# A change to a kernel

A Trainium2 kernel in raw Bass. Each change is traced through the code before it is run; then its result is given, and at the end why.

## The inputs

From the reference program:

~~~python
D_MODEL = 1024
BATCH = 1
SEQ = 256
DEPTH = 1
SB_WIDTH = D_MODEL // 2
SB_HEAD_DIM = 64
SB_HEADS = SB_WIDTH // SB_HEAD_DIM
SB_BLOCK = 128
HGRN_WIDTH = D_MODEL // 2
HGRN_HEAD_DIM = 128
HGRN_HEADS = HGRN_WIDTH // HGRN_HEAD_DIM
HGRN_CHUNK = 64
N_EXPERTS = 32
TOP_K = 4
D_FF = D_MODEL
SWIGLU_ALPHA = 1.702
SWIGLU_LIMIT = 7.0
EXPERT_BLOCK = 128
DEEPNORM_ALPHA = (2 * DEPTH) ** 0.25
DEEPNORM_BETA = (8 * DEPTH) ** -0.25
LN_EPS = 1e-5
RMS_EPS = 1e-6
IN_SPLITS = (SB_WIDTH, SB_WIDTH, SB_WIDTH, HGRN_WIDTH, HGRN_WIDTH, HGRN_WIDTH, HGRN_WIDTH, D_MODEL, D_MODEL)
IN_WIDTH = sum(IN_SPLITS)
D_CONV = D_MODEL
CONV_A_WIDTH = 3
EXPAND = 2
D_INNER = EXPAND * D_MODEL
HEAD_DIM = 64
N_HEADS = D_INNER // HEAD_DIM
N_GROUPS = 4
D_STATE = 128
SSD_CONV_WIDTH = 4
CHUNK = 128
D_XBC = D_INNER + 2 * N_GROUPS * D_STATE
D_FF_2 = 2816
FFN_CONV_WIDTH = 3
N_IN = 2 * D_MODEL + 3 * D_CONV + D_INNER + D_XBC + N_HEADS
EPS = 1e-5
DT_MIN = 1e-3
DT_MAX = 1e-1
def setup_inputs(seed=0):
    out = dict(first_inputs(seed))
    for name, value in second_inputs(seed + 1).items():
        if name != "x":
            out[name + "_2"] = value
    return out
def setup_inputs(seed=0):
    import zlib
    import numpy as np
    out = dict(_drawn_inputs(seed))
    spreads = {}
    factors = {'hgrn_lb_logits': 8.0,
     'hgrn_norm_g': 4.742,
     'router_b': 4.801,
     'expert_b_up': 8.0,
     'expert_b_down': 8.0,
     'ssd_conv_b_2': 4.252,
     'd_skip_2': 8.0,
     'ssd_norm_w_2': 5.812,
     'norm_ffn_w_2': 4.445,
     'ffn_conv_b_2': 6.36,
     'final_norm_w_2': 2.781}
    for name, (base, spread) in spreads.items():
        noise = np.random.default_rng([zlib.crc32(name.encode()), seed]).standard_normal(out[name].shape)
        drawn = base * np.exp(spread * noise) if base else spread * noise
        out[name] = __import__('jax').numpy.asarray(drawn.astype(out[name].dtype))
    for name, factor in factors.items():
        out[name] = (out[name] * factor).astype(out[name].dtype)
    return out
~~~

## The kernel

This version passes the check below. Parts that the changes do not touch are left out, as marked.

~~~python
from collections import namedtuple
from contextlib import ExitStack
import numpy as np
import concourse.bass as bass
from concourse import mybir
from concourse.alu_op_type import AluOpType as ALU
FP32 = mybir.dt.float32
F32R = mybir.dt.float32r
INT32 = mybir.dt.int32
ACT = mybir.ActivationFunctionType
LOG_EXP = "natural_log_exp_and_others"
AX = mybir.AxisListType
P = 128
T = 256
TT = T // P
D = 1024
KD = D // P
COLS = 256
# ... lines 19 to 32 left out
SHARED = ["identity", "strict_upper", "causal", "strict_lower", "ones", "mean512", "stack_iota"]
MIXER1 = ["neg_tri", "neg_diag", "neg_ones", "mean128"] + [f"level{h}" for h in HALVES]
def shape_constants():
    a, b = np.arange(P)[:, None], np.arange(P)[None, :]
    c = {
        "identity": a == b,
# ... lines 39 to 57 left out
        self.eng, self.sem, self.n = eng, sem, 0
# ... lines 59 to 62 left out
    def wait(self, n=None):
        self.eng.wait_ge(self.sem, self.n if n is None else n)
class Stream:
# ... lines 66 to 82 left out
    def lo(self, dve, q, s, size):
# ... lines 84 to 89 left out
class FrontStream:
# ... lines 91 to 110 left out
    def lo(self, dve, n):
# ... lines 112 to 121 left out
def features_out(pe, bank, w, x, j, kt, first=True, last=True, wait_k=None):
# ... lines 123 to 142 left out
class LayerNorm:
    def __init__(self, dve, own, h, stats, mv, var_ready, rstd_ready, g, b, h_ready):
        self.dve, self.own, self.h, self.stats, self.mv = dve, own, h, stats, mv
        self.var_ready, self.rstd_ready, self.g, self.b, self.h_ready = var_ready, rstd_ready, g, b, h_ready
# ... lines 147 to 159 left out
    def scale(self, t):
        self.own.wait()
        self.dve.wait_ge(self.rstd_ready, t + 1)
        self.dve.scalar_tensor_tensor(out=self.h[:, t, :], in0=self.h[:, t, :], scalar=self.mv[:, t, 3:4], in1=self.b,
                                      op0=ALU.mult, op1=ALU.add).then_inc(self.h_ready, 1)
def inverse_root(act, own, dst, tmp, src, scale, bias, signal):
    own.add(act.activation(tmp, src, ACT.Ln, scale=scale, bias=bias))
    own.wait()
    act.activation(dst, tmp, ACT.Exp, scale=-0.5).then_inc(signal, 1)
def mixer1(nc, A, s, out_dbg=None):
    with ExitStack() as ctx:
        def sb(name, shape, dt=FP32):
            return ctx.enter_context(nc.sbuf_tensor(name, shape, dt))
        sems = []
        def sem(name):
            sems.append(nc.alloc_semaphore(name))
            return sems[-1]
# ... lines 177 to 201 left out
        def C(name):
            return s.con[:, SHARED.index(name), :] if name in SHARED else con1[:, MIXER1.index(name), :]
# ... lines 204 to 239 left out
        var_ready, ln_rstd, h_ready, ht_mm, ht_out, lg_mm = (sem(n) for n in (
            "var_ready", "ln_rstd", "h_ready", "ht_mm", "ht_out", "lg_mm"))
# ... lines 242 to 257 left out
        s.alpha_identity, s.gate_t, s.g_ready, s.first_h_ready = alpha_identity, gate_t, g_ready, h_ready
# ... lines 259 to 261 left out
        def split_lo(dve, n):
            if n < N_UNITS:
                st.lo(dve, n)
        def load_slot(sp, n, src, kt, cols):
            st.load(sp, n, src, kt, cols, gemms_after[n - st.SLOTS] if n >= st.SLOTS else None)
        def sync(sp):
# ... lines 268 to 328 left out
            sp.wait_ge(h_ready, 2)
# ... lines 330 to 456 left out
        def vector(dve):
# ... lines 458 to 466 left out
            dve.tensor_scalar(alpha_identity[:, :], C("identity"), DEEPNORM_ALPHA, None, op0=ALU.mult).then_inc(alpha_ready, 1)
# ... lines 468 to 478 left out
            diag = lambda name: C(name).unsqueeze(1).unsqueeze(1).to_broadcast([P, 4, 2, P])
# ... lines 480 to 498 left out
            dve.tensor_copy(s.rows[0:16, 0, :].rearrange("p (a c) -> p a c", a=2),
                            s.dskip[0:16, :].unsqueeze(2).to_broadcast([16, 2, 64])).then_inc(rows_zero, 1)
# ... lines 501 to 543 left out
            def exponent_args(j):
                if j == 0:
                    last = hb[:, :, P - 1:P].to_broadcast([P, 4, P])
                    dve.tensor_tensor(E4[:, :, 0:P], last, hb[:, :, 0:P], ALU.subtract).then_inc(e_args, 1)
                    dve.tensor_copy(E4[:, :, P:T], hb[:, :, P:T]).then_inc(e_args, 1)
                else:
                    h = HALVES[j - 1]
                    (b0, b1), (e0, e1) = halves(b_f, h), halves(E, h)
                    ref = b0[:, :, h - 1:h].to_broadcast([P, 512 // h, h])
# ... lines 553 to 559 left out
            for j in range(10):
# ... lines 561 to 582 left out
                if 2 <= j:
                    m = j - 1
                    name = f"level{HALVES[m - 1]}" if m < 8 else "identity"
                    mask = C(name).unsqueeze(1).to_broadcast([P, 4, P])
                    places_of = C(name).bitcast(INT32).unsqueeze(1).unsqueeze(1).to_broadcast([P, 2, 2, P])
                    dve.wait_ge(lv_mm, m + 1)
                    for c in range(2):
                        src = s.bank[(2 if m % 2 else 4) + c][:, :].rearrange("p (b t) -> p b t", b=4)
                        if m == 1:
                            for hh in range(2):
                                ins = dve.tensor_tensor(score[:, 2 * c + hh, 0:3:2, :], src[:, 2 * hh:2 * hh + 2, :], mask[:, 0:2, :], ALU.mult)
                                if hh:
# ... lines 595 to 631 left out
            norm = LayerNorm(dve, own, s.h, stats, mv, var_ready, ln_rstd, ln_g, ln_b, h_ready)
# ... lines 633 to 713 left out
        def tensor(pe):
            pe.wait_ge(identity_loaded, 16)
            for t in range(TT):
                pe.wait_ge(x_loaded[t], 16)
                for k in range(KD):
                    c, i = k // 2, 2 * (k % 2) + t
                    m = pe.transpose(s.bank[2 + c][:, P * i:P * i + P], s.h[:, t, k * P:k * P + P], C("identity"))
# ... lines 721 to 733 left out
            def z_products(g):
                pe.wait_ge(evacuated[0], 2)
                pe.wait_ge(evacuated[1], 2)
                for hh in range(4):
                    h = 4 * g + hh
                    r = slice(64 * (h % 2), 64 * (h % 2) + 64)
                    if g:
                        pe.wait_ge(w_sum, hh + 1)
                    pe.matmul(s.bank[2 + hh][:, 0:256], lhsT=k_t[r, h // 2, 0:P], rhs=q_t[r, h // 2, :], start=True, stop=True)
                    pe.matmul(s.bank[2 + hh][:, 256:384], lhsT=k_t[r, h // 2, P:T], rhs=q_t[r, h // 2, P:T], start=True, stop=True).then_inc(z_mm, 1)
            def tri_products(g):
# ... lines 745 to 749 left out
                for hh in range(4):
                    bank = s.bank[2 + hh]
                    pe.matmul(bank[:, 0:128], lhsT=C("neg_tri"), rhs=spl[:, hh, 0, :], start=True, stop=True)
                    pe.matmul(bank[:, 128:256], lhsT=C("neg_tri"), rhs=spl[:, hh, 1, :], start=True, stop=False)
                    pe.matmul(bank[:, 128:256], lhsT=C("neg_ones"), rhs=spl[:, hh, 2, :], start=False, stop=True)
                    pe.matmul(bank[:, 256:384], lhsT=C("neg_tri"), rhs=spl[:, hh, 2, :], start=True, stop=True).then_inc(tri_mm, 1)
            def pv(g):
# ... lines 757 to 761 left out
                for hh in range(4):
                    h = 4 * g + hh
                    r, c = slice(64 * (h % 2), 64 * (h % 2) + 64), T * (hh // 2)
                    v = v_tok[:, :, 64 * h:64 * h + 64]
                    w = z[:, hh, :, :].rearrange("p b t -> p (b t)")
# ... lines 767 to 769 left out
            def first_gemm():
                hi, lo = st.w(0, KD, COLS)
                for t in range(TT):
                    c, out = slice(t * P, t * P + P), s.bank[0][:, T * t:T * t + T]
                    for w, x in ((hi, x_hi), (hi, x_lo), (lo, x_hi)):
                        for k in range(KD):
# ... lines 776 to 781 left out
                            if t == 0 and w is lo and k % 4 == 0:
                                pe.wait_ge((first_lo, st.lo_done)[k // 4], 1)
                            m = pe.matmul(out, lhsT=w[:, k, c], rhs=x[:, k, :], start=(w is hi and x is x_hi and k == 0), stop=(w is lo and k == KD - 1))
# ... lines 785 to 793 left out
            for i in range(3):
                pe.transpose(s.bank[6][:, P * i:P * i + P], s.rows[:, i, :], C("identity")).then_inc(tr_done, 1)
# ... lines 796 to 806 left out
            def router_bias_rows():
# ... lines 808 to 810 left out
                for k in range(KD):
                    m = pe.matmul(s.bank[6][:, 0:N_EXPERTS], lhsT=s.col("ln1_b", k).to_broadcast([P, P]), rhs=rw[:, k, :], start=(k == 0), stop=(k == KD - 1))
# ... lines 813 to 868 left out
            for gk in range(4):
                m = pe.transpose(s.bank[4][:, P * gk:P * gk + P], s.bias_rows[:, gk:512:4], C("identity"))
# ... lines 871 to 891 left out
            def keep_clock(n, bank):
                for i in range(n):
                    pe.matmul(s.bank[bank][:, 0:256], lhsT=C("identity"), rhs=s.con[:, 1:3, :].rearrange("p n c -> p (n c)"), start=True, stop=True)
            def turned_rows(t):
                pe.wait_ge(centred, t + 1)
                for c in range(2 * t, 2 * t + 2):
                    for i in range(4):
                        k = 4 * (c % 2) + i
                        m = pe.transpose(s.bank[HT_BANK[c]][:, P * i:P * i + P], s.h[:, t, k * P:k * P + P], C("identity"))
# ... lines 901 to 913 left out
            pe.wait_ge(h_ready, 1)
# ... lines 915 to 924 left out
            pe.wait_ge(h_ready, 2)
            s.residual_row(pe, 1, 0)
        return Programs(sync, gpsimd, scalar, vector, tensor), sems
def experts(nc, A, s):
    UNITS = EXPERT_UNITS
    DVE_STEPS = 5 + 2 * 2
    with ExitStack() as ctx:
        def sb(name, shape, dt=FP32):
            return ctx.enter_context(nc.sbuf_tensor(name, shape, dt))
        sems = []
        def sem(name):
            sems.append(nc.alloc_semaphore(name))
            return sems[-1]
# ... lines 938 to 962 left out
        h_ready = s.h_ready
        C = lambda name: s.con[:, SHARED.index(name), :]
# ... lines 965 to 1055 left out
        def vector_steps(dve, steps):
# ... lines 1057 to 1060 left out
            def scaled_one_hot(t):
                return dve.tensor_scalar(scaled[:, t, :, :], iota.unsqueeze(1).to_broadcast([P, 2, SLOTS]), step_cols[:, 1, t:t + 1],
# ... lines 1063 to 1081 left out
            def step(i, last=False):
                base = i * DVE_STEPS
                one_hots(i, base, last)
                dve.wait_ge(bias_now_ready, i + 1)
                for b in range(2):
                    both = pre[:, b, :, :, :]
                    dve.wait_ge(turned, i * 2 + b + 1)
                    dve.tensor_tensor(both.rearrange("p g k n -> p (g k) n").rearrange("p a (h n) -> p a h n", h=2),
                                      TB[b][:, :].rearrange("p (a h n) -> p a h n", a=4, h=2),
                                      bias_now[:, :, 2 * b:2 * b + 2].unsqueeze(3).to_broadcast([P, 4, 2, SLOTS]), ALU.add).then_inc(bank_t_read, 1)
                    dve.wait_ge(bank_t_read, i * 2 + b + 1)
                    glu, lin = pre[:, b, :, 0, :], pre[:, b, :, 1, :]
                    dve.tensor_scalar(glu, glu, 7.0, None, op0=ALU.min).then_inc(glu_ready, 1)
                    dve.tensor_scalar(lin, lin, 7.0, -7.0, op0=ALU.min, op1=ALU.max).then_inc(dve_own, 1)
                for b in range(2):
                    glu, lin = pre[:, b, :, 0, :], pre[:, b, :, 1, :]
                    g = tanh[:, b, :, :]
                    dve.wait_ge(tanh_ready, i * 2 + b + 1)
                    dve.scalar_tensor_tensor(out=g, in0=g, scalar=1.0, in1=glu, op0=ALU.add, op1=ALU.mult).then_inc(dve_own, 1)
                    dve.wait_ge(dve_own, base + (3 if last else 5) + 2 + b + 1)
                    dve.scalar_tensor_tensor(out=act_t[:, b, :, :, :].rearrange("p g h n -> p g (h n)"), in0=lin, scalar=1.0, in1=g,
                                             op0=ALU.add, op1=ALU.mult).then_inc(act_ready, 1)
                if not last:
                    bias_copy(i + 1).then_inc(bias_now_ready, 1)
# ... lines 1106 to 1117 left out
        def vector(dve):
            vector_steps(dve, None)
            own = Count(dve, ln_own)
            norm = LayerNorm(dve, own, s.h, stats, mv, var_ready, ln_rstd, ln_gb[:, 0, :], ln_gb[:, 1, :], h_ready)
# ... lines 1122 to 1130 left out
        def tensor_steps(pe, first):
# ... lines 1132 to 1145 left out
            def turn_gather(i):
                pe.wait_ge(rows_out, i)
                for q in range(4):
                    first = 256 * (q // 2) + q % 2
                    m = pe.transpose(TB[0][:, P * q:P * q + P], g_rows[:, first:256 * (q // 2) + 256:2], C("identity"))
                m.then_inc(gather_turned, 1)
            def turn_scatter():
                for t in range(TT):
                    m = pe.transpose(TB[1][:, P * t:P * t + P], scaled[:, t, :, :].rearrange("p a n -> p (a n)"), C("identity"))
# ... lines 1155 to 1176 left out
            def turn(b):
                for gk in range(4):
                    m = pe.transpose(TB[b][:, P * gk:P * gk + P], up_rows[:, b, gk:512:4], C("identity"))
# ... lines 1180 to 1188 left out
            def turn_gates():
                pe.wait_ge(s.g_ready, 2)
                for t in range(TT):
                    m = pe.transpose(U[1][0:N_EXPERTS, P * t:P * t + P], s.gate[:, t, :], C("identity"))
# ... lines 1193 to 1257 left out
                    step(0, r)
            else:
                n = n_steps(pe)
                early, last = early_round(pe), last_round(pe)
                with pe.Fori(1, early) as q:
                    for r in range(ROUND):
                        step(q, r)
                for r in range(ROUND):
                    step(early, r, False, 1)
                for r in range(ROUND):
                    step(last, r, r == ROUND - 1, 2)
                pe.wait_ge(y_out, n + 1)
                pe.wait_ge(scatter_out, n)
                for t in range(TT):
                    scatter_rows(t).then_inc(scattered, 1)
        def first_tensor(pe):
            tensor_steps(pe, True)
        def tensor(pe):
            tensor_steps(pe, False)
        return Programs(first_sync, first_gpsimd, first_scalar, first_vector, first_tensor), Programs(sync, gpsimd, scalar, vector, tensor)
def mixer2(nc, A, s):
    XBC_TAPS, A_TAPS, N_HEADS, N_GROUPS = 4, 3, 32, 4
    with ExitStack() as ctx:
        def sb(name, shape, dt=FP32):
            return ctx.enter_context(nc.sbuf_tensor(name, shape, dt))
        sems = []
        def sem(name):
            sems.append(nc.alloc_semaphore(name))
            return sems[-1]
        u_hi, u_lo = sb("u_hi", [P, KD, T], F32R), sb("u_lo", [P, KD, T], F32R)
        ya_hi, ya_lo = sb("ya_hi", [P, KD, T], F32R), sb("ya_lo", [P, KD, T], F32R)
        bcv = sb("b_c_v", [P, 24, T])
        xbc = sb("x_b_c", [P, 24, T])
        with nc.sbuf_tensor("w_dt_hi", [P, KD, N_HEADS], F32R) as w_dt_hi, nc.sbuf_tensor("w_dt_lo", [P, KD, N_HEADS], F32R) as w_dt_lo:
            pass
        zt = sb("z", [P, 16, T])
        dt_heads = zt[0:N_HEADS, 8, :]
        gates = sb("gates_2", [P, 16, T])
        x_tok = bcv[:, 8:24, :].rearrange("p a t -> p (a t)").rearrange("p (t f) -> p t f", t=TT)
        decay = bcv[:, 0:6, :].rearrange("p a t -> p (a t)").rearrange("p (r h b) -> p r h b", r=2, h=2)
        squares = [bcv[:, 6:8, :].rearrange("p a t -> p (a t)"), sb("squares", [P, 2 * T])[:, :]]
        cbm = xbc[:, 16:22, :].rearrange("p a t -> p (a t)").rearrange("p (g n) -> p g n", g=4)
        mv = sb("rms_mv", [P, TT, 3])
        w_dt, dt_bias, a_col = sb("w_dt", [P, KD, N_HEADS]), sb("dt_bias", [P, N_HEADS]), sb("a_log", [P, N_HEADS])
# ... lines 1302 to 1309 stand in the diff
        diag = rstd
        diag = diag[:, :].rearrange("p (t c) -> p t c", t=TT)
        squares_of_h = zt[:, 4:8, :].rearrange("p a t -> p (a t)")
        st = s.back
        evac_sem = [sem(f"m3_evac{i}") for i in range(4)]
        (par_loaded, half_ready, r_ready, diag_ready, ut_mm, ut_hi, ut_lo, dt_mm, dt_raw, dt_ready, acum_mm,
         shift_ready, act_own, dve_own, pool_own) = (sem("m3_" + n) for n in (
            "par_loaded", "half_ready", "r_ready", "diag_ready", "ut_mm", "ut_hi", "ut_lo", "dt_mm", "dt_raw", "dt_ready",
            "acum_mm", "shift_ready", "act_own", "dve_own", "pool_own"))
        tap_done, xbc_ready, cv_ready, conv_a, ya_ready, ya_hi_done, ya_done = (sem("m3_" + n) for n in (
            "tap_done", "xbc_ready", "cv_ready", "conv_a", "ya_ready", "ya_hi_done", "ya_done"))
        (cb_mm, cbm_ready, xt_mm, xtok_ready, row_mm, decay_ready, m_ready, y_mm, y_ready, z_tanh, gated, squared,
         ms_mm, rstd_ready, normed, y_hi, y_done) = (sem("m3_" + n) for n in (
# ... lines 1323 to 1329 stand in the diff
        cols = [2048 + COLS * c for c in range(12)] + [7168 + COLS * c for c in range(12)] + [COLS * c for c in range(4)]
        W_IN = {n: c for n, c in zip(range(28), cols)}
        W_IN.update({32 + c: 5120 + COLS * c for c in range(8)})
        W_IN.update({40 + c: 1024 + COLS * c for c in range(4)})
        S_OUT = [(c, kh) for kh in range(2) for c in range(4)]
        O_OUT = [(c, kh) for c in range(2) for kh in range(2)]
        N_UNITS = 56
        bank_seq = [(n, n % 3) for n in range(44)]
        bank_seq += [(48 + c, c) for c in range(4)]
        bank_of, use_of = {}, {}
        seen = [0, 0, 0, 0]
        for n, b in bank_seq:
            bank_of[n], use_of[n] = b, seen[b]
            seen[b] += 1
        for n in range(44, 48):
            bank_of[n], use_of[n] = bank_of[n + 4], use_of[n + 4]
        def split_hi(act, n):
            st.hi(act, n // 3, n % 3, KD * COLS, n - 2 if n >= 3 else None)
        def split_lo(dve, n):
            st.lo(dve, n // 3, n % 3, KD * COLS)
        def pair(t, c):
            return t[:, 2 * c:2 * c + 2, :].rearrange("p a t -> p (a t)")
        def load_step_widths(sp):
            sp.dma_start(w_dt[:, :, :], A["w_in_2"][0].rearrange("(k p) n -> p k n", p=P)[:, :, 10240:10272]).then_inc(par_loaded, 16)
            sp.dma_start(dt_bias[:, :], A["dt_bias_2"][0].partition_broadcast(P)).then_inc(par_loaded, 16)
            sp.dma_start(a_col[:, :], A["a_log_2"][0].partition_broadcast(P)).then_inc(par_loaded, 16)
        s.load_step_widths = load_step_widths
        def sync(sp):
            w_in = A["w_in_2"][0].rearrange("(k p) n -> p k n", p=P)
            def unit(n):
                if n in W_IN:
                    return w_in[:, :, W_IN[n]:W_IN[n] + COLS]
                if n < 32:
                    return A["w_a_out_2"][0].rearrange("(k p) n -> p k n", p=P)[:, :, COLS * (n - 28):COLS * (n - 27)]
                if n < 52:
                    cb, kh = S_OUT[n - 44]
                    return A["w_s_out_2"][0].rearrange("(a k p) n -> a p k n", p=P, k=KD)[kh, :, :, COLS * cb:COLS * cb + COLS]
                c, kh = O_OUT[n - 52]
                return A["w_o_2"][0].rearrange("(k p) n -> p k n", p=P)[:, 4 * kh:4 * kh + 4, 512 * c:512 * c + 512]
            for n in range(3, 52):
                st.load(sp, n // 3, n % 3, unit(n), KD, COLS)
# ... lines 1371 to 1376 stand in the diff
            for j in range(4):
                c = pair(bcv, 4 + j)
                pool.tensor_tensor(c, c, pair(bcv, 8 + j), ALU.mult).then_inc(cv_ready, 1)
            for j in range(4):
                pool.wait_ge(conv_a, j + 1)
                pool.wait_ge(cv_ready, 4)
                pool.tensor_tensor(pair(bcv, j), pair(bcv, j), pair(bcv, 8 + j), ALU.mult).then_inc(ya_ready, 1)
            for g in range(N_GROUPS):
                y = xbc[:, 4 * g:4 * g + 4, :].rearrange("p a t -> p (a t)")
                pool.wait_ge(y_ready, 4 * g + 4)
                pool.wait_ge(evac_sem[(33 + 2 * g) % 3], use_of[33 + 2 * g] + 1)
                pool.wait_ge(evac_sem[(32 + 2 * g) % 3], use_of[32 + 2 * g] + 1)
                pool.tensor_tensor(y, y, zt[:, 4 * g:4 * g + 4, :].rearrange("p a t -> p (a t)"), ALU.mult).then_inc(gated, 1)
                if g < N_GROUPS - 1:
                    pool.wait_ge(squared, 2 * g + 2)
                    pool.tensor_tensor(squares[0], squares[0], squares[1], ALU.add).then_inc(squares_added, 1)
                pool.wait_ge(rstd_ready, g + 1)
                pool.wait_ge(gated, g + 1)
                pool.tensor_tensor(xbc[:, 4 * g:4 * g + 4, :], xbc[:, 4 * g:4 * g + 4, :],
                                   rstd[:, :].unsqueeze(1).to_broadcast([P, 4, T]), ALU.mult).then_inc(normed, 1)
        def scalar(act):
            own = Count(act, act_own)
            split_hi(act, 1)
            act.wait_ge(par_loaded, 48)
            act.activation(w_dt_hi[:, :, :], w_dt[:, :, :], ACT.Copy).then_inc(w_dt_split, 1)
            for t in range(TT):
                act.wait_ge(s.h_ready, t + 1)
                own.add(act.activation(squares_of_h, s.h[:, t, :], ACT.Square, accum_out=mv[:, t, 0:1]))
                own.wait()
                inverse_root(act, own, mv[:, t, 2:3], mv[:, t, 1:2], mv[:, t, 0:1], 1.0 / D, s.eps_ln, r_ready)
                act.wait_ge(r_ready, t + 1)
                act.activation(diag[:, t, :], C("identity"), ACT.Copy, scale=mv[:, t, 2:3]).then_inc(diag_ready, 1)
            for k in range(KD):
                act.wait_ge(ut_mm, k // 2 + 1)
                act.activation(u_hi[:, k, :], s.bank[3 + k // 2][:, T * (k % 2):T * (k % 2) + T], ACT.Copy, scale=s.col("norm_mix_w_2", k)).then_inc(ut_hi, 1)
            split_hi(act, 2)
            act.wait_ge(dt_heads_mm, 1)
            act.activation(dt_heads, s.bank[7][0:N_HEADS, P:P + T], ACT.Copy).then_inc(dt_copied, 1)
            act.preload_act_table_set(LOG_EXP)
            act.wait_ge(dt_raw, 1)
            own.add(act.activation(dt_tmp[:, :, :], dt[:, :, :], ACT.Abs))
            own.wait()
            own.add(act.activation(dt_tmp[:, :, :], dt_tmp[:, :, :], ACT.Exp, scale=-1.0))
# ... lines 1420 to 1443 left out
            def decays(p):
# ... lines 1445 to 1447 left out
                for hh in range(2):
                    h, row = 2 * p + hh, s.bank[3 + p % 2][:, T * hh:T * hh + T]
                    for b, c in ((0, slice(0, P)), (1, slice(P, T)), (2, slice(P, T))):
                        own.add(act.activation(decay[:, p % 2, hh, P * b:P * b + P], row[:, c], ACT.Relu, scale=-1.0,
                                               bias=shift[:, b, h:h + 1]))
                own.wait()
                both = decay[:, p % 2, :, :].rearrange("p h b -> p (h b)")
                act.activation(both, both, ACT.Exp, scale=-1.0).then_inc(decay_ready, 1)
            def group_squares(g):
                act.wait_ge(gated, g + 1)
                for c in range(2):
                    act.activation(squares[c], pair(xbc, 2 * g + c), ACT.Square, scale=0.5).then_inc(squared, 1)
            def group_rstd(g):
                act.preload_act_table_set(LOG_EXP)
                act.wait_ge(ms_mm, g + 1)
                if g:
                    act.wait_ge(normed, g)
                own.add(act.activation(rstd[:, :], s.bank[7][:, 0:T], ACT.Ln, bias=s.eps_ln))
                own.wait()
                act.activation(rstd[:, :], rstd[:, :], ACT.Exp, scale=-0.5).then_inc(rstd_ready, 1)
            def group_hi(g):
                act.wait_ge(normed, g + 1)
                if g == 2:
                    act.wait_ge(st.gemm_done, 44)
                dst = ya_hi if g < 2 else u_hi
                for i in range(4):
                    act.activation(dst[:, 4 * (g % 2) + i, :], xbc[:, 4 * g + i, :], ACT.Copy,
                                   scale=half_w[:, 4 * g + i:4 * g + i + 1]).then_inc(y_hi, 1)
            for n in range(24, 44):
                if n == 28:
                    decays(0)
                if 28 <= n < 43:
                    decays(n - 27)
                if n < 28:
                    evac(n, pair(gates, n - 24), ACT.Tanh, 0.5)
                elif n < 32:
                    act.wait_ge(st.gemm_done, n + 1)
                elif n < 40:
                    evac(n, pair(zt, n - 32), ACT.Tanh, 0.5, z_tanh)
                else:
                    evac(n, pair(gates, n - 36), ACT.Tanh, 0.5)
                split_hi(act, n + 3)
                if n == 24:
                    act.wait_ge(acum_mm, 1)
# ... lines 1492 to 1498 stand in the diff
                    if n == at + 1:
                        group_rstd(g)
                    if n == at + 2 and g < 2:
                        group_hi(g)
            group_squares(3)
            group_hi(2)
            split_hi(act, 47)
            group_rstd(3)
            group_hi(3)
            for n in range(45, 55):
                if n < 51:
                    split_hi(act, n + 3)
                if 48 <= n < 52:
                    act.wait_ge(merged, n - 47)
                    act.activation(pair(ya_hi, n - 48), pair(gates, n - 44), ACT.Copy, scale=0.5).then_inc(merged_hi, 1)
                if n >= 51:
                    split_hi(act, n + 3)
        def vector(dve):
            own = Count(dve, dve_own)
            step = own.add
            split_lo(dve, 0)
            step(dve.tensor_scalar(half_w[:, :], s.colrange("ssd_norm_w_2", 0, 16), 0.5, None, op0=ALU.mult))
            dve.wait_ge(w_dt_split, 1)
            dve.tensor_tensor(w_dt_lo[:, :, :], w_dt[:, :, :], w_dt_hi[:, :, :].bitcast(FP32), ALU.subtract).then_inc(w_dt_split, 1)
            for k in range(KD):
                dve.wait_ge(ut_hi, 2 * (k // 2) + 2)
                dve.scalar_tensor_tensor(out=u_lo[:, k, :], in0=s.bank[3 + k // 2][:, T * (k % 2):T * (k % 2) + T], scalar=s.col("norm_mix_w_2", k),
                                         in1=u_hi[:, k, :].bitcast(FP32), op0=ALU.mult, op1=ALU.subtract).then_inc(ut_lo, 1)
            for n in range(1, 3):
                split_lo(dve, n)
            dve.wait_ge(dt_mm, 1)
            dve.wait_ge(par_loaded, 48)
            dve.tensor_tensor(dt[:, :, :], s.bank[7][:, 0:64].rearrange("p (t h) -> p t h", t=TT),
                              dt_bias[:, :].unsqueeze(1).to_broadcast([P, TT, N_HEADS]), ALU.add).then_inc(dt_raw, 1)
            dve.wait_ge(dt_raw, 2)
            dve.scalar_tensor_tensor(out=dt[:, :, :], in0=dt[:, :, :], scalar=0.0, in1=dt_tmp[:, :, :], op0=ALU.max, op1=ALU.add).then_inc(dt_ready, 1)
            dve.wait_ge(dt_ready, 1)
            dve.scalar_tensor_tensor(out=loga[:, :, :], in0=dt[:, :, :], scalar=-1.0, in1=a_col[:, :].unsqueeze(1).to_broadcast([P, TT, N_HEADS]),
                                     op0=ALU.mult, op1=ALU.mult).then_inc(dt_ready, 1)
            for n in range(3, 15):
                split_lo(dve, n)
            def conv_a_part(j):
                dve.wait_ge(cv_ready, 4)
# ... lines 1542 to 1565 left out
                                                       in1=o, op0=ALU.mult, op1=ALU.add)
                        if d == XBC_TAPS - 1 and t == 1:
                            ins.then_inc(evac_sem[n % 3], 1)
                        else:
                            step(ins)
                    own.wait()
                split_lo(dve, n + 3)
                if m % 3 == 0:
                    conv_a_part(m // 3)
                if m >= 3 and m % 3 == 2:
                    ya_low(m // 3 - 1)
            def masked_cb(g):
                dve.wait_ge(cb_mm, g + 1)
                dve.wait_ge(cb_mm, 4)
                src, dst = s.bank[3 + g], cbm[:, g, :]
                step(dve.tensor_tensor(dst[:, 0:P], src[:, 0:P], C("causal"), ALU.mult))
                step(dve.tensor_copy(dst[:, P:T], src[:, P:T]))
                dve.tensor_tensor(dst[:, T:T + P], src[:, T:T + P], C("causal"), ALU.mult).then_inc(cbm_ready, 1)
            def x_tokens(f):
                t, q = f // 4, f % 4
                dve.wait_ge(xt_mm, f + 1)
                dve.tensor_tensor(x_tok[:, t, 512 * q:512 * q + 512].rearrange("p (h d) -> p h d", d=64),
                                  s.bank[3 + f % 4][:, :].rearrange("p (h d) -> p h d", d=64),
                                  dt[:, t, 8 * q:8 * q + 8].unsqueeze(2).to_broadcast([P, 8, 64]), ALU.mult).then_inc(xtok_ready, 1)
            def weigh(p):
                dve.wait_ge(decay_ready, p + 1)
                m = decay[:, p % 2, :, :]
                dve.tensor_tensor(m, m, cbm[:, p // 4, :].unsqueeze(1).to_broadcast([P, 2, 384]), ALU.mult).then_inc(m_ready, 1)
            def y_out(p):
                dve.wait_ge(y_mm, p + 1)
                dve.scalar_tensor_tensor(out=xbc[:, p, :], in0=xbc[:, p, :], scalar=s.cols[:, 0, p:p + 1], in1=s.bank[5 + p % 2][:, 0:T],
                                         op0=ALU.mult, op1=ALU.add).then_inc(y_ready, 1)
            def group_lo(g):
                dst_hi, dst_lo = (ya_hi, ya_lo) if g < 2 else (u_hi, u_lo)
                for i in range(4):
                    dve.wait_ge(y_hi, 4 * g + i + 1)
                    k = 4 * (g % 2) + i
                    dve.scalar_tensor_tensor(out=dst_lo[:, k, :], in0=xbc[:, 4 * g + i, :], scalar=half_w[:, 4 * g + i:4 * g + i + 1],
                                             in1=dst_hi[:, k, :].bitcast(FP32), op0=ALU.mult, op1=ALU.subtract).then_inc(y_done, 1)
            for n in range(24, 44):
                if n == 24:
                    ya_low(3)
                if n == 25:
                    for g in range(4):
# ... lines 1610 to 1616 stand in the diff
                    for f in range(4):
                        x_tokens(4 * (n - 26) + f)
                if n >= 28:
                    weigh(n - 28)
                    if n > 28:
                        y_out(n - 29)
                b = bank_of[n]
                if 28 <= n < 32:
                    g = pair(gates, n - 28)
                    dve.wait_ge(st.gemm_done, n + 1)
                    dve.scalar_tensor_tensor(out=g, in0=g, scalar=1.0, in1=s.bank[b][:, :], op0=ALU.add, op1=ALU.mult).then_inc(evac_sem[b], 1)
                if 32 <= n < 40:
                    g = pair(zt, n - 32)
                    dve.wait_ge(z_tanh, n - 31)
                    dve.scalar_tensor_tensor(out=g, in0=g, scalar=1.0, in1=s.bank[b][:, :], op0=ALU.add, op1=ALU.mult).then_inc(evac_sem[b], 1)
                split_lo(dve, n + 3)
                for g, at in ((0, 37), (1, 40)):
                    if n == at:
                        group_lo(g)
            y_out(15)
            group_lo(2)
            split_lo(dve, 47)
            group_lo(3)
            for n in range(45, 52):
                if n >= 48:
                    cb, b = S_OUT[n - 44][0], bank_of[n]
                    g, a = pair(gates, 4 + cb), pair(gates, cb)
                    dve.wait_ge(st.gemm_done, n + 1)
                    dve.scalar_tensor_tensor(out=g, in0=g, scalar=1.0, in1=s.bank[b][:, :], op0=ALU.add, op1=ALU.mult).then_inc(evac_sem[b], 1)
                    dve.wait_ge(evac_sem[b], use_of[n] + 1)
                    dve.tensor_tensor(g, g, a, ALU.add).then_inc(merged, 1)
                    dve.wait_ge(merged_hi, cb + 1)
                    dve.scalar_tensor_tensor(out=pair(ya_lo, cb), in0=g, scalar=0.5, in1=pair(ya_hi, cb).bitcast(FP32),
                                             op0=ALU.mult, op1=ALU.subtract).then_inc(merged_done, 1)
                split_lo(dve, n + 3)
            split_lo(dve, 55)
            for c in range(2):
                for t in range(TT):
                    if t == 0:
                        dve.wait_ge(out_first, c + 1)
                    else:
                        dve.wait_ge(st.gemm_done, 52 + 2 * c + 2)
                    hc = s.h[:, t, 512 * c:512 * c + 512]
                    dve.tensor_tensor(hc, hc, s.bank[4 + 2 * c + t][:, :], ALU.add).then_inc(h_done, 1)
                split_lo(dve, 56 + c)
        def tensor(pe):
            for i in range(6):
                pe.matmul(s.bank[1][:, :], lhsT=C("identity"), rhs=s.con[:, 1:5, :].rearrange("p n c -> p (n c)"), start=True, stop=True)
            pe.wait_ge(s.h_ready, 2)
            for t in range(TT):
                pe.wait_ge(diag_ready, t + 1)
                for k in range(KD):
                    m = pe.matmul(s.bank[3 + k // 2][:, T * (k % 2) + P * t:T * (k % 2) + P * t + P], lhsT=s.h[:, t, k * P:k * P + P], rhs=diag[:, t, :], start=True, stop=True)
                    if t == 1 and k % 2:
                        m.then_inc(ut_mm, 1)
            def gemm(q, i, bank, x, first=True, last=True, used=None, wait_k=None):
                pe.wait_ge(st.lo_done, q * 3 + i + 1)
                if first and not (isinstance(used, int) and used == 0):
                    pe.wait_ge(evac_sem[bank], used)
                features_out(pe, s.bank[bank], st.w(i, KD, COLS), x, 0, KD, first, last, wait_k).then_inc(st.gemm_done, 1)
            def unit(n, x, **kw):
                gemm(n // 3, n % 3, bank_of[n], x, used=use_of[n], **kw)
            u, ya = (u_hi, u_lo), (ya_hi, ya_lo)
            unit(0, u, wait_k=lambda k: pe.wait_ge(ut_lo, k + 1))
            pe.wait_ge(w_dt_split, 2)
            for k in range(KD):
                m = product3(pe, s.bank[7][0:N_HEADS, P:P + T], (w_dt_hi[:, k, :], w_dt_lo[:, k, :]), (u_hi[:, k, :], u_lo[:, k, :]), k == 0, k == KD - 1)
            m.then_inc(dt_heads_mm, 1)
            unit(1, u)
            pe.wait_ge(dt_copied, 1)
            for t in range(TT):
                m = pe.transpose(s.bank[7][:, 32 * t:32 * t + 32], dt_heads[:, P * t:P * t + P], C("identity")[0:N_HEADS, 0:N_HEADS])
            m.then_inc(dt_mm, 1)
            unit(2, u)
            with pe.Fori(1, 8) as q:
                for i in range(3):
                    gemm(q, i, i, u, used=q)
            def row_sums(p):
                if p >= 2:
# ... lines 1696 to 1702 stand in the diff
                pe.wait_ge(m_ready, p + 1)
                if p >= 2:
                    pe.wait_ge(y_ready, p - 1)
                for hh in range(2):
                    r, f = slice(64 * hh, 64 * hh + 64), slice(64 * (2 * p + hh), 64 * (2 * p + hh) + 64)
                    bank, w = s.bank[5 + p % 2], decay[:, p % 2, hh, :]
                    pe.matmul(bank[r, 0:T], lhsT=x_tok[:, 0, f], rhs=w[:, 0:T], start=True, stop=False)
                    m = pe.matmul(bank[r, P:T], lhsT=x_tok[:, 1, f], rhs=w[:, T:T + P], start=False, stop=True)
                m.then_inc(y_mm, 1)
            def mean_squares(g):
                if g < N_GROUPS - 1:
                    parts = 2
                    pe.wait_ge(squares_added, g + 1)
                else:
                    parts = 4
                    pe.wait_ge(squared, 2 * g + 2)
                for i in range(parts):
                    m = pe.matmul(s.bank[7][:, 0:T], lhsT=C("mean512"), rhs=squares[i // 2][:, T * (i % 2):T * (i % 2) + T], start=(i == 0), stop=(i == parts - 1))
                m.then_inc(ms_mm, 1)
            for n in range(24, 28):
                unit(n, u)
                if n == 24:
                    pe.wait_ge(dt_ready, 2)
                    pe.matmul(s.bank[7][:, 0:32], lhsT=C("causal"), rhs=loga[:, 0, :], start=True, stop=True)
                    pe.matmul(s.bank[7][:, 32:64], lhsT=C("strict_lower"), rhs=loga[:, 0, :], start=True, stop=True)
                    pe.matmul(s.bank[7][:, 64:96], lhsT=C("causal"), rhs=loga[:, 1, :], start=True, stop=True)
                    for t in range(TT):
                        for part in range(2):
                            m = pe.matmul(s.bank[7][N_HEADS * part:N_HEADS * part + N_HEADS, P + P * t:2 * P + P * t], lhsT=loga[:, t, :], rhs=C("causal"), start=True, stop=True)
                    m.then_inc(acum_mm, 1)
                if n == 25:
                    pe.wait_ge(xbc_ready, 12)
                    for g in range(N_GROUPS):
                        b_t, c_t = xbc[:, 16 + g, :], xbc[:, 20 + g, :]
                        pe.matmul(s.bank[3 + g][:, 0:T], lhsT=b_t[:, 0:P], rhs=c_t, start=True, stop=True)
                        pe.matmul(s.bank[3 + g][:, T:T + P], lhsT=b_t[:, P:T], rhs=c_t[:, P:T], start=True, stop=True).then_inc(cb_mm, 1)
                if n in (26, 27):
                    for f in range(4 * (n - 26), 4 * (n - 26) + 4):
                        pe.wait_ge(cbm_ready, f + 1) if f < 4 else pe.wait_ge(xtok_ready, f - 3)
                        if f == 0:
                            pe.wait_ge(ya_done, 4)
                        t, q = f // 4, f % 4
                        for i in range(4):
                            m = pe.transpose(s.bank[3 + f % 4][:, P * i:P * i + P], xbc[:, 4 * q + i, P * t:P * t + P], C("identity"))
# ... lines 1747 to 1752 stand in the diff
                    pe.wait_ge(xtok_ready, 6)
                if n + 1 < 44:
                    row_sums(n - 27)
                unit(n, ya if n < 32 else u)
                for g, at in ((0, 35), (1, 38), (2, 42)):
                    if n == at:
                        mean_squares(g)
                if n == 28:
                    pe.wait_ge(xtok_ready, 8)
                scan_out(n - 28)
            pe.wait_ge(y_done, 8)
            for n in range(44, 48):
                if n == 46:
                    mean_squares(3)
                if n == 47:
                    pe.wait_ge(decay_ready, 16)
                unit(n, ya, last=False)
            pe.wait_ge(y_done, 16)
            for n in range(48, 52):
                unit(n, u, first=False)
            def merged_part(part, k):
                if part == 0:
                    pe.wait_ge(merged_done, k // 2 + 1)
                return ya[part][:, k, :]
            for n in range(52, 56):
                c, kh = O_OUT[n - 52]
                pe.wait_ge(st.lo_done, n + 1)
                rows_out(pe, s.bank[4 + 2 * c:6 + 2 * c], st.w(n % 3, 4, 512), 4, lambda part, k: merged_part(part, 4 * kh + k),
                         kh == 0, kh == 1, out_first, st.gemm_done)
        return Programs(sync, gpsimd, scalar, vector, tensor)
def ffn(nc, A, s):
    D_FF, TAPS = 2816, 3
    KF = D_FF // P
    UP_UNITS, DOWN_K = 2 * D_FF // COLS, (4, 4, 4, 4, 4, 2)
    N_UNITS = UP_UNITS + 2 * len(DOWN_K)
    with ExitStack() as ctx:
        def sb(name, shape, dt=FP32):
            return ctx.enter_context(nc.sbuf_tensor(name, shape, dt))
        sems = []
        def sem(name):
            sems.append(nc.alloc_semaphore(name))
            return sems[-1]
        v_hi, v_lo = sb("v_hi", [P, KD, T], F32R), sb("v_lo", [P, KD, T], F32R)
# ... lines 1796 to 1801 left out
        C = lambda name: s.con[:, SHARED.index(name), :]
# ... lines 1803 to 1818 left out
        def split_lo(dve, n):
            if n < N_UNITS:
                st.lo(dve, (BASE + n) // 3, (BASE + n) % 3, size(n))
# ... lines 1822 to 1857 left out
        def scalar(act):
            own = Count(act, act_own)
            act.preload_act_table_set(LOG_EXP)
            for c in range(2):
                for t in range(TT):
                    square_half(act, own, 0, t, c, s.h_done)
                    if c:
                        root_of(act, own, 0, t)
                        act.activation(diag[:, t, :], C("identity"), ACT.Copy, scale=mv[:, t, 4:5]).then_inc(diag_ready, 1)
# ... lines 1867 to 1981 left out
def whole_block(nc, A, out):
    with ExitStack() as ctx:
        def sb(name, shape, dt=FP32):
            return ctx.enter_context(nc.sbuf_tensor(name, shape, dt))
        s = Shared()
        s.bank = [ctx.enter_context(nc.psum_tensor(f"bank{i}", [P, 512], FP32)) for i in range(8)]
# ... lines 1988 to 2029 left out
        with nc.sbuf_tensor("expert_weights", [P, 3, KD * 512], FP32) as s.expert_weights, \
# ... lines 2031 to 2044 left out
            s.h_ready = nc.alloc_semaphore("m2_h_ready")
# ... lines 2046 to 2116 left out
~~~

## The check

Each version is built for the chip and then run in the instruction-level simulator with its race detector on. The run must end, and the outputs must be finite and agree with the reference within bounds. A version can fail by a data race, a semaphore race, a deadlock, NaN or inf, wrong values, a read of memory that it has not written, or a refusal by the build. The simulator fills memory that was never written with NaN and refuses most reads of bytes that still belong to an earlier tile.

## Change 1, to the kernel above

~~~diff
--- before.py
+++ after.py
@@ -1302,8 +1302,8 @@
         dt, loga = sb("dt", [P, TT, N_HEADS]), sb("log_a", [P, TT, N_HEADS])
         dt_tmp = sb("dt_tmp", [P, TT, N_HEADS])
         shift = sb("decay_shift", [P, 3, N_HEADS])
-        acum = sb("acum_hi_lo", [2 * N_HEADS, T], F32R)
-        pick = sb("pick_head", [2 * N_HEADS, N_HEADS], F32R)
+        acum = sb("acum_hi_lo", [P, T], F32R)
+        pick = sb("pick_head", [P, N_HEADS], F32R)
         rstd = sb("group_rstd", [P, T])
         half_w = sb("half_norm_w", [P, 16])
         C = lambda name: s.con[:, SHARED.index(name), :]
@@ -1323,7 +1323,7 @@
             "cb_mm", "cbm_ready", "xt_mm", "xtok_ready", "row_mm", "decay_ready", "m_ready", "y_mm", "y_ready", "z_tanh",
             "gated", "squared", "ms_mm", "rstd_ready", "normed", "y_hi", "y_done"))
         w_dt_split, dt_heads_mm, dt_copied = sem("m3_w_dt_split"), sem("m3_dt_heads_mm"), sem("m3_dt_copied")
-        squares_added = sem("m3_squares_added")
+        squares_added, rest_zero = sem("m3_squares_added"), sem("m3_rest_zero")
         merged, merged_hi, merged_done, out_first, h_done = (sem("m3_" + n) for n in (
             "merged", "merged_hi", "merged_done", "out_first", "h_done"))
         s.h_done = h_done
@@ -1371,6 +1371,9 @@
             for n in range(52, N_UNITS):
                 st.load(sp, n // 3, n % 3, unit(n), 4, 512)
         def gpsimd(pool):
+            pool.wait_ge(s.h_ready, 2)
+            pool.memset(acum[2 * N_HEADS:P, :].bitcast(FP32), 0.0).then_inc(rest_zero, 1)
+            pool.memset(pick[2 * N_HEADS:P, :].bitcast(FP32), 0.0).then_inc(rest_zero, 1)
             pool.wait_ge(evac_sem[2], 4)
             pool.wait_ge(evac_sem[1], 4)
             pool.wait_ge(evac_sem[0], 4)
@@ -1492,7 +1495,7 @@
                     for b, scale in ((0, 1.0), (1, -1.0), (2, 1.0)):
                         own.add(act.activation(shift[:, b, :], s.bank[7][:, 32 * b:32 * b + 32], ACT.Copy, scale=scale))
                     own.wait()
-                    act.activation(acum[:, :], s.bank[7][0:2 * N_HEADS, P:P + T], ACT.Copy).then_inc(shift_ready, 1)
+                    act.activation(acum[0:2 * N_HEADS, :], s.bank[7][0:2 * N_HEADS, P:P + T], ACT.Copy).then_inc(shift_ready, 1)
                 for g, at in ((0, 34), (1, 37), (2, 41)):
                     if n == at:
                         group_squares(g)
@@ -1610,7 +1613,7 @@
                         masked_cb(g)
                     dve.wait_ge(shift_ready, 1)
                     lo = slice(N_HEADS, 2 * N_HEADS)
-                    step(dve.tensor_tensor(pick[:, :], C("identity")[0:2 * N_HEADS, 0:N_HEADS], C("identity")[0:2 * N_HEADS, lo], ALU.add))
+                    step(dve.tensor_tensor(pick[0:2 * N_HEADS, :], C("identity")[0:2 * N_HEADS, 0:N_HEADS], C("identity")[0:2 * N_HEADS, lo], ALU.add))
                     own.wait()
                     dve.tensor_tensor(acum[lo, :], s.bank[7][lo, P:P + T], acum[lo, :].bitcast(FP32), ALU.subtract).then_inc(shift_ready, 1)
                 if n in (26, 27):
@@ -1696,7 +1699,7 @@
                     pe.wait_ge(decay_ready, p - 1)
                 for hh in range(2):
                     h = 2 * p + hh
-                    out, head = s.bank[3 + p % 2][:, T * hh:T * hh + T], pick[:, h:h + 1].to_broadcast([2 * N_HEADS, P])
+                    out, head = s.bank[3 + p % 2][:, T * hh:T * hh + T], pick[:, h:h + 1].to_broadcast([P, P])
                     m = pe.matmul(out, lhsT=head, rhs=acum[:, :], start=True, stop=True)
                 m.then_inc(row_mm, 1)
             def scan_out(p):
@@ -1747,6 +1750,7 @@
                         m.then_inc(xt_mm, 1)
             pe.wait_ge(xtok_ready, 5)
             pe.wait_ge(shift_ready, 2)
+            pe.wait_ge(rest_zero, 2)
             row_sums(0)
             for n in range(28, 44):
                 if n == 28:
~~~

### Trace

1. The diff, hunk by hunk.
- Hunk 1: `acum` grows from [64, 256] to [128, 256] and `pick` from [64, 32] to [128, 32], both F32R in SBUF.
- Hunk 2: a new semaphore `rest_zero`.
- Hunk 3: GpSimd waits `s.h_ready >= 2`, then memsets `acum[64:128, :]` and `pick[64:128, :]` through `.bitcast(FP32)` to 0.0, each adding 1 to `rest_zero`.
- Hunk 4: the ScalarE copy from bank 7 now names `acum[0:64, :]`.
- Hunk 5: the VectorE add now names `pick[0:64, :]`.
- Hunk 6: `head` is broadcast to [128, 128]; the unchanged `rhs=acum[:, :]` now spans 128 partitions; output in banks 3 and 4.
- Hunk 7: TensorE waits `rest_zero >= 2` before `row_sums(0)`.

2. Space. Per partition `acum` takes 256 × 4 = 1024 bytes and `pick` 32 × 4 = 128 bytes, before and after. A tensor of fewer than 128 partitions still reserves its bytes on all 128, so addresses and total stay as they were. One semaphore is added; the total count cannot be formed from the printed lines.

3. Who writes each byte before the first read by `row_sums(0)`?
- `acum[0:64]`: ScalarE at n == 24, after `act.wait_ge(acum_mm, 1)`, raising `shift_ready` to 1.
- `acum[32:64]`: rewritten by VectorE at n == 25 after `dve.wait_ge(shift_ready, 1)`, raising `shift_ready` to 2.
- `pick[0:64]`: VectorE; `own.wait()` follows it, before the subtract that makes `shift_ready` 2.
- `acum[64:128]`, `pick[64:128]`: the two memsets, `rest_zero` 1 and 2.

TensorE waits `shift_ready >= 2` and `rest_zero >= 2`. All 128 rows of both tensors are written under their own names and ordered before the read, so no NaN fill reaches the array.

4. Values. For p = 0, hh = 0: h = 0, `pick[:, 0]` has ones at rows 0 and 32, from `identity[0:64, 0:32] + identity[0:64, 32:64]`, and zeros at rows 64 to 127. The output is `acum[0] + acum[32]` plus 64 terms of 0 × 0. For p = 7, hh = 1: h = 15, rows 15 and 47, bank 4, columns 256 to 511. The last call is n = 42, `row_sums(15)`: h = 30 and 31, rows 31 and 63, bank 4. Zero added to a finite sum leaves it unchanged. Shapes: lhsT [128, 128], rhs [128, 256], output [128, 256] inside one bank; contraction lengths agree at 128.

5. `rest_zero`. One engine increments it, twice, by 1; the only wait is for 2, the full count. No mix of increments can meet the wait early. No loop repeats these increments.

6. Neighbours on GpSimd. The two memsets write different tensors and neither reads. The Trainium skill, page "GPSIMD Engine Reference", warns that consecutive Pool instructions are no barrier between cores; that concerns a read of what another core wrote. The next Pool instruction touches `bcv` only, after three `evac_sem` waits, so it reads nothing that the memsets wrote. ScalarE and VectorE write rows 0 to 63, the memsets rows 64 to 127: disjoint bytes.

7. Can the new `pool.wait_ge(s.h_ready, 2)` stall? `s.h_ready` is the semaphore `m2_h_ready`, handed to the `LayerNorm` in `experts`, whose `scale(t)` adds 1 per token tile. TensorE in `mixer2` already holds `pe.wait_ge(s.h_ready, 2)` at its start, and ScalarE waits for 1 and then 2, so the count reaches 2. The Pool program of `mixer2` could reach its `evac_sem` waits before the change, so it reaches the new wait too. The memsets need nothing from `mixer2`'s TensorE, so `rest_zero` reaches 2 without a cycle.

8. Do the memsets overwrite bytes that `experts` still uses? This is the one new early access. `experts` allocates through an `ExitStack` that closes when it returns its programs, so `mixer2` tensors may lie on the same addresses. Before the change the first write to these column ranges came at n == 24, and rows 64 to 127 were never touched. Now the write comes directly after `h_ready` reaches 2.
- VectorE in `experts`: `scale(1)` begins with `self.own.wait()` and waits `rstd_ready >= 2`; the increment to 2 rides on the final scale. Earlier normalisation work is therefore complete, and so is ScalarE's `inverse_root`, which signals `rstd_ready`.
- TensorE in `experts`: its last printed work is `scatter_rows(t).then_inc(scattered, 1)`, after `y_out >= n + 1` and `scatter_out >= n`. The expert steps feed this, and the normalisation needs its result.
- The scale itself reads `s.h`, `mv`, `ln_gb` and completes at the increment.

The lines that tie `scattered` to the normalisation (1122 to 1130), the expert tensors (938 to 962) and the order of programs (2046 to 2116) are left out. On the printed lines, `h_ready == 2` marks the last result of `experts`, and every printed user of expert memory lies upstream of it. Tensors that live across stages (`s.h`, `s.con`) are allocated in `whole_block`, outside both stacks. No unordered pair can be named.

9. The alias `w_dt_hi`, `w_dt_lo` is freed at once and overlaps what follows it, 2 × 1024 bytes at the start of `zt`. `acum` and `pick` are allocated well after `zt`, `gates_2` and `squares`, and their addresses have not moved, so the memsets miss that range.

10. Legality. GpSimd writes SBUF only here, no PSUM. The start partition is 64 and the count 64, a quadrant boundary, taken through dim 0; elements are 4 bytes at 4-byte addresses. The memset writes an F32R tensor through an FP32 view, and a matmul then reads it as F32R. The other writers of `acum` and `pick` write with the F32R type. Whether the build demands that every producer of an F32R operand has that type, the Trainium skill does not say. The value 0.0 has the same all-zero bits either way, so the question is one of refusal only and stays open as a residual risk.

11. VectorE inputs in hunk 5 are unchanged: both slices of `identity` start at partition 0, the same quadrant. The PSUM side is unchanged as well: `start=True, stop=True` on each matmul, the same banks, guarded by `decay_ready >= p - 1` and the `xtok_ready` waits of 5 and 6. No wait was removed.

12. Weighing. Steps 3 and 4 give full coverage and equal values; steps 5 and 7 exclude a semaphore race and a cycle. Two risks remain, neither shown by a printed line: a refusal of the FP32-view memset on an F32R operand, and an expert access to reused bytes that `h_ready` does not order. The riskiest new access is the early memset of `acum[64:128]` and `pick[64:128]`, closed on the earlier side by `pool.wait_ge(s.h_ready, 2)` and on the later side by `pe.wait_ge(rest_zero, 2)`. The version should pass.

Verdict before the run: it passes the check (chance of passing: 80 in 100).

### Result

The version failed with a data race.

~~~text
RaceCondition: Serialization hazard (Pool instruction with Q7 core 0 writing SBUF partitions 64-79 then Pool instruction with Q7 core 4 writing SBUF partitions 64-79): the earlier instruction is Pool instruction #9 and engine Pool is only synchronized with Pool instructions through #7 when the current instruction issues; two Q7 cores both reading, or both writing, the same 16 SBUF partitions at the same time can corrupt data and hang the Pool engine (seen on trn2 hardware). Make the Pool engine wait for the earlier instruction's completion before it issues the current one.
Earlier instruction:
I-3719 :  PL Memset out=[dt.float32@pick_head_set+2048:[[32, 64], [1, 32]]] mode=Const constant=0  update:S[m3_rest_zero]++1
Current instruction:
I-3723 :  PL TensorTensor wait:S[m3_evac0]>=4 out=[dt.float32@b_c_v_set+2048:[[6144, 128], [1, 512]]] in=[dt.float32@b_c_v_set+2048:[[6144, 128], [1, 512]], dt.float32@b_c_v_set+4096:[[6144, 128], [1, 512]]] op=AluOpType.mult  update:S[m3_cv_ready]++1
~~~

## Trying a fix

The message sets the zeroing of `pick[2 * N_HEADS:P, :]`, Pool instruction #9, against the first `pool.tensor_tensor(c, c, ...)` on `bcv`, which waits `m3_evac0` >= 4. Q7 cores count from an operand's start partition. The memset starts at 64, so core 0 writes 64-79; the product starts at 0, so core 4 writes 64-79. Disjoint bytes do not help. The three `evac_sem` waits count other work, so Pool is synchronised with itself only through #7. Both memsets added in the third hunk stay open; they share cores and partitions, so that pair is harmless. The repair must make Pool wait for both completions before a full-height instruction. `rest_zero` counts them; one wait after the second memset covers every later Pool instruction. The other printed Pool compute instructions of `mixer2` start at partition 0.

~~~diff
--- before.py
+++ after.py
@@ -1375,4 +1375,5 @@
             pool.memset(acum[2 * N_HEADS:P, :].bitcast(FP32), 0.0).then_inc(rest_zero, 1)
             pool.memset(pick[2 * N_HEADS:P, :].bitcast(FP32), 0.0).then_inc(rest_zero, 1)
+            pool.wait_ge(rest_zero, 2)
             pool.wait_ge(evac_sem[2], 4)
             pool.wait_ge(evac_sem[1], 4)
~~~

With `pool.wait_ge(rest_zero, 2)` both memsets are complete before the first product on `bcv` issues, so cores 0 and 4 cannot meet on partitions 64-79. The count is exact: two increments of 1, both issued earlier by Pool, so no deadlock follows and TensorE's wait for 2 is unaffected. No space is added. What remains is a fault that the early stop hid, such as reuse of expert memory; this looks unlikely. Chance of passing: 88 in 100.

The patched version passed the check.

The pass confirms that a Pool wait on both memsets removes the reported hazard, and that neither the FP32-view memset nor the early write fails the check; the patched version was not run on a chip. The patch cures the fault and keeps the whole change. It gives up only the freedom of Pool to reach its three `evac_sem` waits with the memsets still in flight. The printed code shows no other place to mend.

## Why change 1 failed

The deciding rule comes from the message: two Pool instructions may not both write, or both read, the same 16 partitions through different Q7 cores without a completion wait, whichever tensors they name. In the printed Pool program of `mixer2` before the change, the unwaited `pool.tensor_tensor` neighbours all span 128 partitions, so each partition kept its core. The message cites corruption and hangs on trn2. This kernel on a chip is not run.

The trace in hindsight. Step 6 reached the right pair and closed it wrongly: "The next Pool instruction touches `bcv` only, after three `evac_sem` waits, so it reads nothing that the memsets wrote." It assumed that disjoint tensors and the absence of a read make Pool neighbours safe, and it cited the `evac_sem` waits without asking whether any follows `rest_zero`. The skill's warning about reads of another core's writes was taken as the whole rule.

The code showed what was needed: the start partitions of the two instructions, and that only TensorE waits on `rest_zero`. Step 10 noted the start partition but tested legality alone. Step 12 then listed only two remaining risks and called the memsets "closed" on the later side by `pe.wait_ge(rest_zero, 2)`, a TensorE wait that does not hold back the first product on `bcv`.

In step 4, rows 31 and 63 belong to h = 31 alone; h = 30 picks rows 30 and 62. Step 12's two residual risks, the FP32-view memset and the early write after `h_ready`, both stand in the patched version, which built and passed in the simulator.

To carry over. When a change adds a GpSimd compute instruction, compare its operands with those of the GpSimd compute instructions before and after it that are not yet ordered by a wait. Where both write, or both read, the same partitions from different start partitions, check that the later one issues only after the earlier one has completed, even if the tensors are disjoint. GpSimd must itself wait, on the earlier one's completion semaphore or on a signal that comes after that completion, or execute an explicit drain between the two. A wait by another engine does not supply that order unless GpSimd then waits for a signal that follows it.
